# A change to a kernel

A Trainium2 kernel in raw Bass. Each change is traced through the code before it is run; then its result is given, and at the end why.

## The inputs

From the reference program:

~~~python
D_MODEL = 1024
BATCH = 1
SEQ = 512
DEPTH = 2
HEAD_DIM = 64
ATTN_HEADS = 8
ATTN_KV_HEADS = 2
ATTN_GROUP = ATTN_HEADS // ATTN_KV_HEADS
WINDOW = 128
ATTN_BLOCK = 128
ROPE_THETA = 10000.0
RET_HEADS = 4
RET_DK = 64
RET_DV = 64
RET_CHUNK = 128
GLA_HEADS = 4
GLA_DK = 32
GLA_DV = 64
GLA_CHUNK = 64
GLA_GATE_RANK = 16
GLA_GATE_NORMALIZER = 16.0
EPS = 1e-6
ATTN_W = ATTN_HEADS * HEAD_DIM
RET_W = RET_HEADS * RET_DV
GLA_W = GLA_HEADS * GLA_DV
D_MIX = ATTN_W + RET_W + GLA_W
IN_SIZES = (
    ATTN_HEADS * HEAD_DIM, ATTN_KV_HEADS * HEAD_DIM, ATTN_KV_HEADS * HEAD_DIM, ATTN_W,
    RET_HEADS * RET_DK, RET_HEADS * RET_DK, RET_HEADS * RET_DV, RET_W,
    GLA_HEADS * GLA_DK, GLA_HEADS * GLA_DK, GLA_HEADS * GLA_DV, GLA_W,
    GLA_GATE_RANK,
)
D_IN = sum(IN_SIZES)
IN_SPLITS = [int(s) for s in np.cumsum(IN_SIZES)[:-1]]
GRID_W = 64
CTX_LEN = 256
Q_BLOCK = 128
NEG_INF = -1e30
A_Q_HEADS = 8
A_KV_HEADS = 2
A_GROUP = A_Q_HEADS // A_KV_HEADS
B_HEADS = 8
def setup_inputs(seed=0):
    out = dict(first_inputs(seed))
    for name, value in second_inputs(seed + 1).items():
        if name != "x":
            out[name + "_2"] = value
    return out
def setup_inputs(seed=0):
    import zlib
    import numpy as np
    out = dict(_drawn_inputs(seed))
    spreads = {}
    factors = {'b_mod': 2.86,
     'pre_norm_gain': 3.553,
     'post_norm_gain': 6.371,
     'attn_sinks': 8.0,
     'gla_gate_b': 8.0,
     'gla_norm_gain': 8.0,
     'ev_sink_2': 8.0,
     'ev_q_norm_2': 6.237,
     'od_qk_norm_2': 8.0,
     'od_lambda_2': 8.0,
     'od_subln_2': 2.746}
    for name, (base, spread) in spreads.items():
        noise = np.random.default_rng([zlib.crc32(name.encode()), seed]).standard_normal(out[name].shape)
        drawn = base * np.exp(spread * noise) if base else spread * noise
        out[name] = __import__('jax').numpy.asarray(drawn.astype(out[name].dtype))
    for name, factor in factors.items():
        out[name] = (out[name] * factor).astype(out[name].dtype)
    return out
~~~

## The kernel

This version passes the check below. Parts that the changes do not touch are left out, as marked.

~~~python
from contextlib import ExitStack
import math
import numpy as np
import concourse.bass as bass
from concourse import mybir
F32 = mybir.dt.float32
F32R = mybir.dt.float32r
BF16 = mybir.dt.bfloat16
I32 = mybir.dt.int32
U32 = mybir.dt.uint32
ALU = mybir.AluOpType
ACT = mybir.ActivationFunctionType
AX = mybir.AxisListType.X
P = 128
D = 1024
# ... lines 16 to 18 left out
XT = S // P
CT = CTX // P
TOK = S + CTX
DEPTH = 2
EPS = 1e-6
NEG = -1e30
HALF = 512
# ... lines 26 to 35 left out
def _layout(widths):
    at, cols = 0, {}
# ... lines 38 to 45 left out
TWO_COLS, TWO_W = _layout([("window", 2 * P), ("cos64", 4 * 64), ("sin64", 4 * 64), ("cos32", 4 * 32),
# ... lines 47 to 90 left out
        for name, parts in (("cos", cos), ("sin", sin)):
# ... lines 92 to 94 left out
class Signal:
    def __init__(self, sem):
        self.sem, self.planned = sem, 0
    def plan(self, n):
        before = self.planned
        self.planned += n
        return before
class Steps:
    def __init__(self, eng, sem):
        self.eng, self.sem, self.n = eng, sem, 0
# ... lines 105 to 108 left out
    def chain(self, ins):
        self.eng.wait_ge(self.sem, self.mark(ins))
def build(nc, a, out, stop=None):
    with ExitStack() as ctx:
# ... lines 113 to 115 left out
        def at(name, shape, dt, offset):
            assert offset + int(np.prod(shape[1:])) * mybir.dt.size(dt) <= room, (name, offset)
            return nc.alloc_sbuf_tensor_at(name, shape, dt, offset=base + offset)
        def static(name, shape, dt=F32):
            t = at(name, shape, dt, place[0])
            place[0] += (int(np.prod(shape[1:])) * mybir.dt.size(dt) + 31) // 32 * 32
            return t
# ... lines 123 to 130 left out
        def signal(name):
            return Signal(ctx.enter_context(nc.semaphore(name)))
        ps = ctx.enter_context(nc.psum_tensor("ps", [P, 8, HALF], F32))
        X = static("x_tokens", [P, XT + CT, D])
# ... lines 135 to 140 left out
        aux_at = place[0]
        static("aux_room", [P, 3 * 2 * HALF])
        con = static("static_constants", [P, STATIC_W])
        gate_rows_at = place[0]
        gate_rows = static("gate_rows", [P, 4, D])
        mod_cols = static("mod_columns", [P, 8, KT, 2])
        c_raw = static("c_raw", [P, 3, KT])
# ... lines 148 to 155 stand in the diff
        window = static("window_bf16", [P, 2 * P], BF16)
        small_at, SMALL = place[0], 5440
# ... lines 158 to 163 left out
        xn = take("x_normed", [P, XT + CT, D])
        junk = take("square_junk", [P, D])
        h_full = take("h_full", [P, 2, HALF])
        take = region(arena)
        Y = take("y_tokens", [P, XT + CT, D])
        act_t = take("ffn_hidden", [P, 2, 6, TOK], F32R)
        res_junk = at("residual_junk", [P, D], F32, arena + (XT + CT) * D * 4)
        dve_s = act_s = pool_s = None
        load_in = signal("inputs_landed")
# ... lines 173 to 175 left out
        out_landed = signal("out_landed")
        dve_step, act_step, pool_step = signal("dve_step"), signal("act_step"), signal("pool_step")
        units_done = {"act": 0, "pool": 0, "pe": 0}
        phases_done = {"pe": 0, "act": 0, "dve": 0, "pool": 0}
        def phase_end(eng, name):
            phases_done[name] += 1
# ... lines 182 to 190 stand in the diff
        def ring_slot(sp, kind):
            u = len(stream)
            if u >= 4:
                before, n = stream[u - 4]
                sp.wait_ge((w_lo_ready if before == "weight" else mod_unit).sem, n + 1)
# ... lines 196 to 202 left out
        def weights_high(act, k, n):
# ... lines 204 to 209 left out
            act.activation(w_hi[:, i % 2, 0:k * n], w_raw[:, u % 4, 0:k * n], ACT.Copy).then_inc(w_hi_ready.sem, 1)
# ... lines 211 to 230 left out
        class ModJob:
            jobs = turns = 0
            def __init__(self, w, bias, kind, gain, conds, targets, half, col, acc):
                self.k, ModJob.jobs = ModJob.jobs, ModJob.jobs + 1
                self.w, self.bias = w[:, col:col + HALF], bias[col:col + HALF]
                self.kind, self.conds, self.targets, self.half = kind, conds, targets, half
                self.gain = None if gain is None else gain[half * HALF:(half + 1) * HALF]
                self.acc = acc[:, self.k % 2]
                self.turn0 = ModJob.turns
                self.turns = len(conds) if kind == "gate" else 1
                ModJob.turns += self.turns
                turns_before.append(self.turn0)
                self.side_bias = mod_side[self.k % 2].plan(16) + 16
                if gain is not None:
                    self.side_gain = mod_side[2].plan(16) + 16
# ... lines 246 to 315 left out
        class Modulation:
            def __init__(self, jobs):
                self.jobs = jobs
# ... lines 319 to 322 left out
            def vector(self, dve):
                for job in self.jobs:
                    for q in range(4):
                        job.sum(dve, q)
            def tensor(self, pe):
                for job in self.jobs:
                    job.turn(pe)
# ... lines 330 to 332 left out
            def gpsimd(self, pool):
                pass
        sq_ready, ms_ready, rstd_ready, xn_ready = (signal(n) for n in ("squares_ready", "meansq_ready", "rstd_ready", "xn_ready"))
        ht_turned, ht_high, ht_full, ht_low = (signal(n) for n in ("ht_turned", "ht_high", "ht_full", "ht_low"))
        def wait_features(pe, source, kt):
# ... lines 338 to 349 stand in the diff
                self.g0 = ht_turned.plan(len(self.groups))
                for s in (ht_high, ht_low):
                    s.plan(len(self.groups))
# ... lines 353 to 374 stand in the diff
                    if g >= 2:
                        dve.wait_ge(ht_low.sem, self.g0 + g - 1)
# ... lines 377 to 386 stand in the diff
                    pool.wait_ge(ht_full.sem, self.f0 + g + 1)
                    pool.wait_ge(ht_high.sem, self.g0 + g + 1)
                    pool.tensor_tensor(HT[:, 1, kt, tiles[0] * P:tiles[0] * P + n], h_full[:, g % 2, 0:n], hi.bitcast(F32),
                                       ALU.subtract).then_inc(ht_low.sem, 1)
            def tensor(self, pe):
                for g, (kt, r, tiles) in enumerate(self.groups):
                    if g >= 8:
                        pe.wait_ge(ht_full.sem, self.f0 + g - 7)
                    for i, t in enumerate(tiles):
                        if kt == 0:
                            pe.wait_ge(xn_ready.sem, self.x0 + t + 1)
# ... lines 398 to 404 stand in the diff
                self.src = src
                kinds = [range(0, XT), range(XT, tiles)][:1 + (tiles > XT)]
                self.groups = [(kt, kind) for kt in range(KT) for kind in kinds]
                self.g0 = ht_turned.plan(len(self.groups))
                for s in (ht_high, ht_low):
                    s.plan(len(self.groups))
                self.bank_signal, self.bank0 = ht_low, self.g0
            def tensor(self, pe):
                for g, (kt, tiles) in enumerate(self.groups):
                    if g >= 8:
                        pe.wait_ge(ht_low.sem, self.g0 + g - 7)
                    for i, t in enumerate(tiles):
                        ins = pe.transpose(ps[:, g % 8, i * P:(i + 1) * P], self.src(t, kt), ident)
                    ins.then_inc(ht_turned.sem, 1)
            def scalar(self, act):
                for _ in range(2):
                    weights_high(act, *self.prime)
                for g, (kt, tiles) in enumerate(self.groups):
                    n = len(tiles) * P
                    act.wait_ge(ht_turned.sem, self.g0 + g + 1)
                    act.activation(HT[:, 0, kt, tiles[0] * P:tiles[0] * P + n], ps[:, g % 8, 0:n], ACT.Copy).then_inc(ht_high.sem, 1)
            def vector(self, dve):
                for g, (kt, tiles) in enumerate(self.groups):
                    n = len(tiles) * P
                    dve.wait_ge(ht_high.sem, self.g0 + g + 1)
                    dve.tensor_tensor(HT[:, 1, kt, tiles[0] * P:tiles[0] * P + n], ps[:, g % 8, 0:n],
                                      HT[:, 0, kt, tiles[0] * P:tiles[0] * P + n].bitcast(F32), ALU.subtract).then_inc(ht_low.sem, 1)
            def gpsimd(self, pool):
                for _ in range(2):
                    weights_low(pool, *self.prime)
            def sync(self, sp):
                pass
        acc_ready, acc_free = signal("acc_ready"), signal("acc_free")
        class Linear:
            def __init__(self, w, chunks, dst, mods=()):
                self.w, self.chunks, self.dst = w, chunks, dst
                self.mods = list(mods) + [[]] * (len(chunks) - len(mods))
# ... lines 442 to 447 stand in the diff
                eng.wait_ge(acc_free.sem, self.f0 + sum(len(t) for _, _, t in self.chunks[:c + 1]))
# ... lines 449 to 457 left out
            def scalar(self, act):
                before = []
                for c, ((c0, n, tiles), jobs) in enumerate(zip(self.chunks, self.mods)):
                    steps = self.beside["act"].get(c, [])
                    for q in range(4):
# ... lines 463 to 466 left out
                        if q == 1:
                            for job in before:
                                job.keep(act)
                    before = jobs
                for job in before:
# ... lines 472 to 477 stand in the diff
                    for q in range(4):
                        if c or q >= 2:
                            weights_low(pool, 2, n)
                        if q < len(steps):
                            steps[q](pool)
            def tensor(self, pe):
                first = 0
                for (c0, n, tiles), jobs in zip(self.chunks, self.mods):
                    for q in range(4):
                        w = weights_use(pe, 2, n)
                        for i, t in enumerate(tiles, first):
                            if q == 0 and i >= 6:
                                pe.wait_ge(acc_free.sem, self.f0 + i - 5)
# ... lines 491 to 507 left out
            def vector(self, dve):
                i = ready = 0
                for c, ((c0, n, tiles), jobs) in enumerate(zip(self.chunks, self.mods)):
# ... lines 511 to 515 left out
                    for t in tiles:
# ... lines 517 to 520 left out
                            dve.wait_ge(w_used.sem, self.w0 + 4 * (c + 1))
                        dve.tensor_copy(self.dst(t, c0, n), ps[:, i % 6, 0:n]).then_inc(acc_free.sem, 1)
# ... lines 523 to 555 stand in the diff
        s_scored, s_max, s_exp, s_turned, s_kept_a, s_kept_v, s_summed, s_out = (signal("att_" + n) for n in (
            "scored", "max", "exp", "turned", "kept_act", "kept_dve", "summed", "out"))
        class Attention:
            def __init__(self, units, probs, probs_t, stats, neg_sinks=None, sinks=None, neg_lambda=None):
                self.units, self.probs, self.probs_t, self.stats = units, probs, probs_t, stats
                self.neg_sinks, self.sinks, self.neg_lambda = neg_sinks, sinks, neg_lambda
                n = len(units)
                self.b = {s: s.plan(n) for s in (s_scored, s_max, s_exp, s_turned, s_summed, s_out)}
                self.ka = s_kept_a.plan((n + 1) // 2)
                self.kv = s_kept_v.plan(n // 2)
            def wait(self, eng, s, count):
                if count > 0:
                    eng.wait_ge(s.sem, self.b[s] + count)
            def wait_kept(self, eng, u):
                if u >= 0:
                    s, before = ((s_kept_a, self.ka), (s_kept_v, self.kv))[u % 2]
                    eng.wait_ge(s.sem, before + u // 2 + 1)
            def scores(self, u):
                return ps[:, 2 * (u % 2):2 * (u % 2) + 2, :].rearrange("p b n -> p (b n)")
            def tensor(self, pe):
                n = len(self.units)
                for step in range(n + 3):
                    u = step
                    if u < n:
                        un, sc = self.units[u], self.scores(u)
                        self.wait(pe, s_exp, u - 1)
# ... lines 582 to 589 left out
                    if 0 <= u < n:
                        blocks = len(self.units[u]["values"])
                        self.wait(pe, s_exp, u + 1)
# ... lines 593 to 598 left out
                    if 0 <= u < n:
                        vals = self.units[u]["values"]
                        self.wait_kept(pe, u)
                        self.wait(pe, s_out, u - 1)
# ... lines 603 to 606 left out
            def copy_probs(self, eng, act, u, sig):
                w = len(self.units[u]["values"]) * P
                eng.wait_ge(s_turned.sem, self.b[s_turned] + u + 1)
                self.wait(eng, s_summed, u - 1)
# ... lines 611 to 613 left out
            def scalar(self, act):
                n, st = len(self.units), self.stats
                for step in range(n + 2):
                    u = step
                    if u < n:
# ... lines 619 to 624 left out
                        ins = act.activation(self.probs[:, u % 2, 0:w], self.scores(u)[:, 0:w], ACT.Exp, bias=st[:, 1, r:r + 1],
                                             scale=un["scale"], accum_out=st[:, 2, r:r + 1])
# ... lines 627 to 644 left out
                            ins = dve.tensor_scalar(st[:, 1, r:r + 1], st[:, 0, r:r + 1], -un["scale"], self.neg_sinks[:, h:h + 1],
                                                    ALU.mult, ALU.min)
                        else:
                            ins = dve.tensor_scalar(st[:, 1, r:r + 1], st[:, 0, r:r + 1], -un["scale"], None, ALU.mult)
# ... lines 649 to 676 left out
            def gpsimd(self, pool):
                pass
# ... lines 679 to 697 left out
        class Pieces:
            def __init__(self, groups, pool=None):
                self.groups, self.pool = groups, pool
                self.t0 = made.plan(len(groups))
                self.kept = []
                free = 0
                for g in groups:
                    if "mask" in g or free % 2:
                        s = kept_v
                    else:
                        s = kept_a
                    free += "mask" not in g
                    self.kept.append((s, s.plan(1) + 1))
            def tensor(self, pe):
                for g, group in enumerate(self.groups):
# ... lines 713 to 716 left out
                    for op in group["ops"]:
# ... lines 718 to 720 left out
                        else:
                            _, (p0, p1), col, n, pairs = op[:5]
                            first, last = op[5] if len(op) > 5 else (True, True)
# ... lines 724 to 742 left out
                            ins = eng.tensor_scalar(dst, src, group["scale"], None, ALU.mult)
# ... lines 744 to 748 left out
            def vector(self, dve):
                self.keep(dve, kept_v)
            def gpsimd(self, pool):
                if self.pool:
                    self.pool(pool)
            def sync(self, sp):
                pass
        class Work:
            def __init__(self, act=None, dve=None, pool=None, sp=None):
                none = lambda eng: None
                self.scalar, self.vector, self.gpsimd, self.sync = act or none, dve or none, pool or none, sp or none
            def tensor(self, pe):
                pass
        f_silu, f_full, f_high, f_low = (signal("ffn_" + n) for n in ("silu", "full", "high", "low"))
        f_out, f_added = signal("ffn_out_ready"), signal("ffn_out_added")
# ... lines 764 to 774 stand in the diff
                self.b = {s: s.plan(n) for s, n in ((f_silu, GROUPS), (f_full, 2 * GROUPS), (f_high, 2 * GROUPS), (f_low, 2 * GROUPS),
                                                    (f_out, len(self.parts) * 2 * (tiles - 1)), (f_added, len(self.parts) * 2 * tiles))}
                self.w0 = w_used.plan(6 * GROUPS)
# ... lines 778 to 785 left out
            def wait(self, eng, s, n):
                if n > 0:
                    eng.wait_ge(s.sem, self.b[s] + n)
# ... lines 789 to 804 left out
            def split_hidden(self, eng, g, act):
                n, lane = self.T * P, g % 3
                for a in range(2):
                    full = full_t[:, a, 0:n]
                    high, low = (act_t[:, s, 2 * lane + a, 0:n] for s in range(2))
                    self.wait(eng, f_full, 2 * g + a + 1)
                    if act:
                        eng.activation(high, full, ACT.Copy).then_inc(f_high.sem, 1)
                    else:
                        self.wait(eng, f_high, 2 * g + a + 1)
                        eng.tensor_tensor(low, full, high.bitcast(F32), ALU.subtract).then_inc(f_low.sem, 1)
            def scalar(self, act):
                n, before = self.T * P, None
                w, k = self.segs[0][1], len(self.segs)
                for p, part in enumerate(self.parts):
                    for g in part:
# ... lines 821 to 828 left out
                        self.wait(act, f_full, 2 * g)
# ... lines 830 to 832 left out
                        before = g
                    for i in range(2 * len(part)):
                        weights_high(act, 2, HALF)
                        if i == 1:
                            self.split_hidden(act, before, True)
                            before = None
# ... lines 839 to 844 stand in the diff
                    for g in part:
                        if g:
# ... lines 847 to 852 left out
                        before = g
                    for i in range(2 * len(part)):
                        weights_low(pool, 2, HALF)
                        if i == 1:
                            self.split_hidden(pool, before, False)
                            before = None
            def vector(self, dve):
                w, k, i = self.segs[0][1], len(self.segs), 0
                n = self.T * P
                for p, part in enumerate(self.parts):
                    units = self.mod_units(p)
                    for g in part:
# ... lines 865 to 868 left out
                        self.wait(dve, f_silu, g + 1)
                        dve.wait_ge(w_used.sem, self.up_unit[g])
                        self.wait(dve, f_low, 2 * g)
# ... lines 872 to 875 left out
                    for h in range(2):
                        for t in range(self.T):
                            i += 1
                            y = Y[:, t, h * HALF:(h + 1) * HALF]
                            if t < self.T - 1:
                                self.wait(dve, f_out, i - (2 * p + h))
# ... lines 882 to 885 left out
                            else:
                                self.wait(dve, f_added, i - 2 * self.T)
                                ins = dve.tensor_tensor(y, y, ps[:, t, :], ALU.add)
                            ins.then_inc(f_added.sem, 1)
            def tensor(self, pe):
                k, i = len(self.segs), 0
                for p, part in enumerate(self.parts):
                    for g in part:
                        for what, free in ((0, f_silu), (4, f_full)):
                            for half in range(2):
                                w = weights_use(pe, 4, GROUP)
                                if half == 0:
                                    self.wait(pe, free, g if free is f_silu else 2 * g)
# ... lines 899 to 1004 left out
        schedule = []
        def setup_phases():
# ... lines 1007 to 1017 left out
            def sp(eng):
                for dst, src in loads:
                    eng.dma_start(dst, src, allow_slow_non_contiguous=True).then_inc(load_in.sem, 16)
            def act(eng):
                eng.wait_ge(load_in.sem, total)
                for cond, r, raw in ((0, 0, 0), (0, 1, 0), (1, 0, 1), (1, 1, 2)):
                    eng.activation(c_act[:, cond, :, r], c_raw[:, raw, :], ACT.Silu)
            def dve(eng):
# ... lines 1026 to 1030 left out
                eng.wait_ge(load_in.sem, total)
# ... lines 1032 to 1066 left out
            return runs
        def mods_one(l, vectors):
# ... lines 1069 to 1075 stand in the diff
                (gla_gain[:, :], a["gla_norm_gain"][l].partition_broadcast(P)),
            ]
            loaded = load_in.plan(16 * len(small_loads)) + 16 * len(small_loads)
            barrier = len(schedule)
            def sp(eng):
                if barrier:
                    sp_waits_phase(eng, barrier)
                for dst, src in small_loads:
                    eng.dma_start(dst, src, allow_slow_non_contiguous=True).then_inc(load_in.sem, 16)
            def dve(eng):
# ... lines 1086 to 1091 stand in the diff
            gates = mods_one(l, [(2, "gate", a["post_norm_gain"][l], [0])])
            if l == 0:
                ahead = mods_one(1, [(0, "shift", None, [4]), (1, "scale", a["pre_norm_gain"][1], [5])])
# ... lines 1095 to 1098 left out
            def rotate_columns(which, c0, c1, chunk):
                def step(eng):
# ... lines 1101 to 1105 left out
            def silu_columns(c0, n, chunk, t):
                def step(eng):
# ... lines 1108 to 1232 left out
            def dve(eng):
                for t in range(XT):
                    for i, (c0, gc) in enumerate(((RQ, RG), (GQ, GG))):
                        z = P1[:, t, c0:c0 + 256]
                        r = headr[:, 16 * i + 4 * t:16 * i + 4 * t + 4].unsqueeze(2).to_broadcast([P, 4, 64])
# ... lines 1238 to 1243 stand in the diff
            schedule.append(Residual([0] * XT))
        g_ref, g_fac, g_ql, g_kl, g_mm, g_cp = (signal("gla_" + n) for n in ("distance", "factor", "q_level", "k_level", "scored", "placed"))
        class GlaLevels:
            def __init__(self):
                n = len(LEVELS)
                self.b = {s: s.plan(n) for s in (g_ref, g_fac, g_ql, g_kl)}
                self.b[g_mm], self.b[g_cp] = g_mm.plan(n + 1), g_cp.plan(n + 1)
            def wait(self, eng, s, n):
                if n > 0:
                    eng.wait_ge(s.sem, self.b[s] + n)
            def place(self, dve, l):
                mask = c1t("levels")[:, l * P:(l + 1) * P].bitcast(U32).unsqueeze(1).to_broadcast([P, XT, P])
                self.wait(dve, g_mm, l + 1)
                self.wait(dve, g_cp, l)
# ... lines 1258 to 1261 left out
            def vector(self, dve):
# ... lines 1263 to 1265 left out
                for step in range(n + 2):
                    if step < n:
# ... lines 1268 to 1271 left out
                        self.wait(dve, g_fac, step - 1)
# ... lines 1273 to 1275 left out
                    if 0 <= l < n:
                        self.wait(dve, g_fac, l + 1)
                        self.wait(dve, g_mm, l - 1)
# ... lines 1279 to 1282 left out
            def scalar(self, act):
                for l in range(len(LEVELS)):
                    self.wait(act, g_ref, l + 1)
                    self.wait(act, g_ql, l - 1)
                    self.wait(act, g_kl, l - 1)
                    act.activation(g_exp[:, l % 2], g_dist[:, l % 2], ACT.Exp, scale=-1.0 / GATE_NORM).then_inc(g_fac.sem, 1)
            def gpsimd(self, pool):
                for l in range(len(LEVELS)):
                    self.wait(pool, g_fac, l + 1)
                    self.wait(pool, g_mm, l - 1)
                    pool.tensor_tensor(g_k[:, l % 2], gkT[:, :], g_exp[:, l % 2], ALU.mult).then_inc(g_kl.sem, 1)
            def tensor(self, pe):
                n = len(LEVELS)
                for l in range(n + 1):
                    if l < n:
                        self.wait(pe, g_ql, l + 1)
                        self.wait(pe, g_kl, l + 1)
                    self.wait(pe, g_cp, l - 1)
                    q, k = (g_q[:, l % 2], g_k[:, l % 2]) if l < n else (gqT[:, :], gkT[:, :])
                    for h in range(4):
                        rows = slice(32 * h, 32 * h + 32)
                        for t in range(XT):
                            ins = pe.matmul(ps[:, 4 * (l % 2) + h, tok(t)], k[rows, tok(t)], q[rows, tok(t)], start=True, stop=True)
                    ins.then_inc(g_mm.sem, 1)
            def sync(self, sp):
                pass
        con2 = at("constants_two", [P, TWO_W], F32, aux_at)
# ... lines 1310 to 1349 left out
        def tables_phase():
            barrier, loaded = len(schedule), load_in.plan(16) + 16
            def sp(eng):
                sp_waits_phase(eng, barrier)
                eng.dma_start(con2[:, :], a["two"]).then_inc(load_in.sem, 16)
            def dve(eng):
# ... lines 1356 to 1362 stand in the diff
                (qn_col[:, :], a["ev_q_norm_2"][0].rearrange("(k p) -> p k", p=P)),
                (kvn_col[:, :], a["ev_kv_norm_2"][0].rearrange("(p o) -> p o", o=1)),
            ]
            loaded = load_in.plan(16 * len(small_loads)) + 16 * len(small_loads)
            def sp(eng):
                sp_waits_phase(eng, barrier)
                for dst, src in small_loads:
                    eng.dma_start(dst, src, allow_slow_non_contiguous=True).then_inc(load_in.sem, 16)
            def dve(eng):
# ... lines 1372 to 1379 stand in the diff
            schedule.append(Linear(a["ev_w_in_2"][0], [(0, 512, allt), (512, 416, allt), (928, 256, allt)],
                                   lambda t, c0, n: PE_[:, t, c0:c0 + n], [jobs[0:2], jobs[2:4]]))
# ... lines 1382 to 1390 left out
            def sp(eng):
                sp_waits_phase(eng, barrier2)
                eng.dma_start(w_uq[:, :, :], a["ev_w_uq_2"][0].rearrange("(k p) n -> p k n", p=P)).then_inc(load_in.sem, 16)
                eng.dma_start(w_ukv[:, :], a["ev_w_ukv_2"][0]).then_inc(load_in.sem, 16)
# ... lines 1395 to 1408 left out
            def dve(eng):
                eng.wait_ge(load_in.sem, loaded2)
# ... lines 1411 to 1418 left out
            for kv in range(2):
                groups += both(lambda t: PE_[:, t, 512 + 64 * kv:576 + 64 * kv],
                               [(0, 64, lambda c, kv=kv: kaT[0:64, kv, 0, c]), (0, 64, lambda c, kv=kv: kaT[64:P, kv, 1, c])])
                groups += both(lambda t: PE_[:, t, 768 + P * kv:768 + P * (kv + 1)], [(0, P, lambda c, kv=kv: cqT[:, kv, c])],
                               scale=qn_col[:, kv:kv + 1])
# ... lines 1424 to 1449 left out
            for four in range(2):
# ... lines 1451 to 1461 left out
                for t in allt:
                    for i in range(4):
# ... lines 1464 to 1466 left out
                        keys = [(kbT[:, i, c0:c0 + n], c0 if t < XT else 0) for c0, n in spans]
# ... lines 1468 to 1473 stand in the diff
                                   [jobs[0:2], jobs[2:4]]))
            schedule.append(Residual([0] * XT + [1] * CT))
            schedule.append(NormTransposed(True, 2, 3, (4, GROUP)))
            g = lambda i: a["norm_g_2"][1, i]
            jobs = mods_two(1, [(0, "shift", None, [4]), (1, "scale", g(0), [5])], 2, mod_acc_gates)
# ... lines 1479 to 1485 stand in the diff
                (lam_in[:, :, :], a["od_lambda_2"][0].partition_broadcast(P)),
                (sub_gain[:, :], a["od_subln_2"][0].partition_broadcast(P)),
# ... lines 1488 to 1493 stand in the diff
                eng.wait_ge(load_in.sem, loaded)
                eng.tensor_scalar(sub_gain[:, :], sub_gain[:, :], 1.0 - LAM_INIT, None, ALU.mult)
                pairs = lam_in[:, :, :].rearrange("p (a b) d -> p a b d", b=2)
                dve_s.chain(eng.tensor_tensor(lam_prod[:, :, :], pairs[:, :, 0, :], pairs[:, :, 1, :], ALU.mult))
                eng.tensor_reduce(lam_sum[:, :], lam_prod[:, :, :], AX, ALU.add)
            schedule.append(Work(sp=sp, dve=dve))
            schedule.append(Work(act=lambda eng: eng.activation(lam_prod[:, 0, 0:2], lam_sum[:, :], ACT.Exp)))
            def dve(eng):
# ... lines 1502 to 1510 stand in the diff
                                   lambda t, c0, n: PO[:, t, c0:c0 + n], [[job] for job in jobs]))
            linear = schedule[-1]
# ... lines 1513 to 1518 stand in the diff
                    dve_s.chain(eng.tensor_tensor(sq, z, z, ALU.mult))
                    dve_s.chain(eng.tensor_reduce(headsq[:, t * 10 + h0:t * 10 + h1], heads_view(sq, h1 - h0), AX, ALU.add))
                eng.tensor_scalar(headms[:, 0:60], headsq[:, 0:60], 1.0 / 64, EPS, ALU.mult, ALU.add).then_inc(ms_ready.sem, 1)
            def head_rstd(i):
                def step(eng):
                    c = slice(15 * i, 15 * i + 15)
                    eng.wait_ge(ms_ready.sem, m0 + 1)
                    eng.tensor_tensor(headr[:, c], headms[:, c], half64[:, c], ALU.pow).then_inc(rstd_ready.sem, 1)
                return step
            def norm_heads(eng):
                eng.wait_ge(rstd_ready.sem, r0 + 4)
# ... lines 1530 to 1540 left out
            def rotate_diff(c0, chunk):
                def step(eng):
# ... lines 1543 to 1586 left out
            schedule.append(MixTransposed(lambda t, kt: PO[:, t, (kt * P if kt < 4 else 256 + kt * P):(kt * P if kt < 4 else 256 + kt * P) + P], XT))
            schedule.append(Linear(a["od_w_out_2"][0], [(n * HALF, HALF, xt) for n in range(2)], lambda t, c0, n: Y[:, t, c0:c0 + n]))
# ... lines 1589 to 1596 stand in the diff
            marks.append(len(schedule))
        layer_even()
        marks.append(len(schedule))
        layer_odd()
# ... lines 1601 to 1603 left out
        globals()["PHASES"] = [type(p).__name__ for p in schedule if not flows(p)]
        block = ctx.enter_context(nc.Block())
        @block.sync
# ... lines 1607 to 1615 stand in the diff
                phase.tensor(pe)
                if not flows(phase):
# ... lines 1618 to 1635 left out
        def _(pool):
            nonlocal pool_s
            pool_s = Steps(pool, pool_step.sem)
# ... lines 1639 to 1663 left out
~~~

## The check

Each version is built for the chip and then run in the instruction-level simulator with its race detector on. The run must end, and the outputs must be finite and agree with the reference within bounds. A version can fail by a data race, a semaphore race, a deadlock, NaN or inf, wrong values, a read of memory that it has not written, or a refusal by the build. The simulator fills memory that was never written with NaN and refuses most reads of bytes that still belong to an earlier tile.

## Change 1, to the kernel above

~~~diff
--- before.py
+++ after.py
@@ -148,8 +148,8 @@
         c_act = static("c_act", [P, 2, KT, 2])
         mod_bias = static("mod_bias", [P, 2, HALF])
         mod_gain = static("mod_gain", [P, HALF])
-        sumsq = static("sumsq", [P, 8])
-        meansq = static("meansq", [P, 8])
+        sumsq = static("sumsq", [P, 2, 8])
+        meansq = static("meansq", [P, 2, 8])
         rstd = static("rstd", [P, 32])
         minus_half = static("minus_half", [P, 32])
         identb = static("ident_bf16", [P, P], BF16)
@@ -182,9 +182,9 @@
             eng.drain().then_inc(phase_done.sem, 1)
             eng.wait_ge(phase_done.sem, 4 * phases_done[name])
         def flows(phase):
-            return isinstance(phase, (NormTransposed, MixTransposed))
+            return isinstance(phase, (NormTransposed, MixTransposed)) or (isinstance(phase, Residual) and not phase.last)
         def sp_waits_phase(sp, n):
-            assert not flows(schedule[n - 1])
+            assert not (n and flows(schedule[n - 1]))
             sp.wait_ge(phase_done.sem, 4 * sum(not flows(p) for p in schedule[:n]))
         stream = []
         ring = {"weight": [], "mod": []}
@@ -338,12 +338,20 @@
             pe.wait_ge(ht_low.sem, source.g0 + (kt + 1) * len(source.groups) // KT)
         def wait_bank(pe, source, bank):
             pe.wait_ge(source.bank_signal.sem, source.bank0 + len(source.groups) - 8 + bank + 1)
+        x_added = signal("x_added")
+        def row_rstd(pool, which, t, squares):
+            pool.wait_ge(sq_ready.sem, squares)
+            ms = meansq[:, which, t:t + 1]
+            pool_s.chain(pool.tensor_scalar(ms, sumsq[:, which, t:t + 1], 1.0 / D, EPS, ALU.mult, ALU.add))
+            pool.tensor_tensor(rstd[:, 8 * which + t:8 * which + t + 1], ms, minus_half[:, 0:1], ALU.pow).then_inc(rstd_ready.sem, 1)
         class NormTransposed:
-            def __init__(self, with_ctx, shift, scale, prime):
-                self.prime = prime
+            def __init__(self, with_ctx, shift, scale, prime, sp=None):
+                self.prime, self.sp = prime, sp
+                self.before = schedule[-1]
+                self.added = self.before.x0 if isinstance(self.before, Residual) else None
                 self.T = XT + (CT if with_ctx else 0)
                 self.shift, self.scale = shift, scale
-                self.q0, self.m0, self.r0 = sq_ready.plan(self.T), ms_ready.plan(1), rstd_ready.plan(1)
+                self.q0, self.r0 = sq_ready.plan(self.T), rstd_ready.plan(self.T)
                 self.x0 = xn_ready.plan(self.T)
                 kinds = [(0, range(0, XT)), (1, range(XT, XT + CT))][:1 + with_ctx]
                 self.groups = [(kt, r, tiles) for kt in range(KT) for r, tiles in kinds]
@@ -353,22 +361,24 @@
                 self.f0 = ht_full.plan(len(self.groups))
                 self.bank_signal, self.bank0 = ht_full, self.f0
             def scalar(self, act):
-                for t in range(self.T):
-                    if t:
-                        act.wait_ge(sq_ready.sem, self.q0 + t)
-                    act.activation(junk[:, :], X[:, t, :], ACT.Square, accum_out=sumsq[:, t:t + 1]).then_inc(sq_ready.sem, 1)
                 for _ in range(2):
                     weights_high(act, *self.prime)
+                for step in range(self.T + 1):
+                    t = step
+                    if t < self.T:
+                        if self.added is not None and t < self.before.T:
+                            act.wait_ge(x_added.sem, self.added + t + 1)
+                        act.wait_ge(sq_ready.sem, self.q0 + t)
+                        act.activation(junk[:, :], X[:, t, :], ACT.Square, accum_out=sumsq[:, 1, t:t + 1]).then_inc(sq_ready.sem, 1)
+                    t = step - 1
+                    if t >= 0:
+                        act.wait_ge(rstd_ready.sem, self.r0 + t + 1)
+                        act.activation(xn[:, t, :], X[:, t, :], ACT.Copy, scale=rstd[:, 8 + t:9 + t]).then_inc(xn_ready.sem, 1)
                 for g, (kt, r, tiles) in enumerate(self.groups):
                     n = len(tiles) * P
                     act.wait_ge(ht_full.sem, self.f0 + g + 1)
                     act.activation(HT[:, 0, kt, tiles[0] * P:tiles[0] * P + n], h_full[:, g % 2, 0:n], ACT.Copy).then_inc(ht_high.sem, 1)
             def vector(self, dve):
-                dve.wait_ge(sq_ready.sem, self.q0 + self.T)
-                dve.tensor_scalar(meansq[:, 0:self.T], sumsq[:, 0:self.T], 1.0 / D, EPS, ALU.mult, ALU.add).then_inc(ms_ready.sem, 1)
-                dve.wait_ge(rstd_ready.sem, self.r0 + 1)
-                for t in range(self.T):
-                    dve.tensor_scalar(xn[:, t, :], X[:, t, :], rstd[:, t:t + 1], None, ALU.mult).then_inc(xn_ready.sem, 1)
                 for g, (kt, r, tiles) in enumerate(self.groups):
                     n = len(tiles) * P
                     dve.wait_ge(ht_turned.sem, self.g0 + g + 1)
@@ -377,10 +387,10 @@
                     dve.tensor_scalar(h_full[:, g % 2, 0:n], ps[:, g % 8, 0:n], mod_cols[:, self.scale, kt, r:r + 1],
                                       mod_cols[:, self.shift, kt, r:r + 1], ALU.mult, ALU.add).then_inc(ht_full.sem, 1)
             def gpsimd(self, pool):
-                pool.wait_ge(ms_ready.sem, self.m0 + 1)
-                pool.tensor_tensor(rstd[:, 0:self.T], meansq[:, 0:self.T], minus_half[:, 0:self.T], ALU.pow).then_inc(rstd_ready.sem, 1)
                 for _ in range(2):
                     weights_low(pool, *self.prime)
+                for t in range(self.T):
+                    row_rstd(pool, 1, t, self.q0 + t + 1)
                 for g, (kt, r, tiles) in enumerate(self.groups):
                     n = len(tiles) * P
                     hi = HT[:, 0, kt, tiles[0] * P:tiles[0] * P + n]
@@ -398,7 +408,8 @@
                         ins = pe.transpose(ps[:, g % 8, i * P:(i + 1) * P], xn[:, t, kt * P:(kt + 1) * P], ident)
                     ins.then_inc(ht_turned.sem, 1)
             def sync(self, sp):
-                pass
+                if self.sp:
+                    self.sp(sp)
         class MixTransposed:
             prime = (2, HALF)
             def __init__(self, src, tiles):
@@ -442,6 +453,7 @@
                 self.a0 = acc_ready.plan(sum(len(t) - 1 for _, _, t in chunks))
                 self.f0 = acc_free.plan(sum(len(t) for _, _, t in chunks))
                 self.w0 = w_used.plan(4 * len(chunks))
+                self.residual = None
                 self.source = schedule[-1]
                 self.beside = {"dve": {}, "act": {}, "pool": {}}
             def wait_copied(self, eng, c):
@@ -472,6 +484,11 @@
                     job.keep(act)
                 for step in self.beside["act"].get(len(self.chunks), []):
                     step(act)
+                if self.residual:
+                    T = self.residual.T
+                    for t in range(T):
+                        act.wait_ge(acc_free.sem, self.f0 + T + t + 1)
+                        self.residual.square(act, t, res_junk[:, :])
             def gpsimd(self, pool):
                 for c, (c0, n, tiles) in enumerate(self.chunks):
                     steps = self.beside["pool"].get(c, [])
@@ -523,33 +540,32 @@
                         i += 1
         y_gated = signal("y_gated")
         class Residual:
-            def __init__(self, gates):
-                self.gates, self.T = gates, len(gates)
-                self.q0, self.m0, self.r0 = sq_ready.plan(self.T), ms_ready.plan(1), rstd_ready.plan(1)
+            def __init__(self, gates, last=False):
+                self.gates, self.T, self.last = gates, len(gates), last
+                self.q0, self.r0, self.x0 = sq_ready.plan(self.T), rstd_ready.plan(self.T), x_added.plan(self.T)
                 self.y0 = y_gated.plan(self.T)
+                schedule[-1].residual = self
+            def square(self, act, t, junk):
+                if t:
+                    act.wait_ge(sq_ready.sem, self.q0 + t)
+                act.activation(junk, Y[:, t, :], ACT.Square, accum_out=sumsq[:, 0, t:t + 1]).then_inc(sq_ready.sem, 1)
+            def gpsimd(self, pool):
+                for t in range(self.T):
+                    row_rstd(pool, 0, t, self.q0 + t + 1)
+            def vector(self, dve):
+                for step in range(self.T + 1):
+                    t = step
+                    if t < self.T:
+                        dve.tensor_tensor(Y[:, t, :], Y[:, t, :], gate_rows[:, self.gates[t], :], ALU.mult).then_inc(y_gated.sem, 1)
+                    t = step - 1
+                    if t >= 0:
+                        dve.wait_ge(y_gated.sem, self.y0 + t + 1)
+                        dve.wait_ge(rstd_ready.sem, self.r0 + t + 1)
+                        dve.scalar_tensor_tensor(out=X[:, t, :], in0=Y[:, t, :], scalar=rstd[:, t:t + 1], in1=X[:, t, :],
+                                                 op0=ALU.mult, op1=ALU.add).then_inc(x_added.sem, 1)
+            def tensor(self, pe):
+                pass
             def scalar(self, act):
-                for t in range(self.T):
-                    if t:
-                        act.wait_ge(sq_ready.sem, self.q0 + t)
-                    act.activation(res_junk[:, :], Y[:, t, :], ACT.Square, accum_out=sumsq[:, t:t + 1]).then_inc(sq_ready.sem, 1)
-            def gpsimd(self, pool):
-                pool.wait_ge(ms_ready.sem, self.m0 + 1)
-                pool.tensor_tensor(rstd[:, 0:self.T], meansq[:, 0:self.T], minus_half[:, 0:self.T], ALU.pow).then_inc(rstd_ready.sem, 1)
-                for t in range(1, self.T, 3):
-                    pool.wait_ge(y_gated.sem, self.y0 + t + 1)
-                    pool.tensor_tensor(X[:, t, :], X[:, t, :], Y[:, t, :], ALU.add)
-            def vector(self, dve):
-                dve.wait_ge(sq_ready.sem, self.q0 + self.T)
-                dve.tensor_scalar(meansq[:, 0:self.T], sumsq[:, 0:self.T], 1.0 / D, EPS, ALU.mult, ALU.add).then_inc(ms_ready.sem, 1)
-                dve.wait_ge(rstd_ready.sem, self.r0 + 1)
-                for t, g in enumerate(self.gates):
-                    dve.scalar_tensor_tensor(out=Y[:, t, :], in0=Y[:, t, :], scalar=rstd[:, t:t + 1], in1=gate_rows[:, g, :],
-                                             op0=ALU.mult, op1=ALU.mult).then_inc(y_gated.sem, 1)
-                for t in range(self.T):
-                    if t % 3 != 1:
-                        dve.wait_ge(y_gated.sem, self.y0 + t + 1)
-                        dve.tensor_tensor(X[:, t, :], X[:, t, :], Y[:, t, :], ALU.add)
-            def tensor(self, pe):
                 pass
             def sync(self, sp):
                 pass
@@ -764,11 +780,13 @@
         GROUP = 256
         GROUPS = FFN // GROUP
         silu_t = at("ffn_silu", [P, 2, TOK], F32, aux_at)
+        ffn_junk = at("ffn_square_junk", [P, D], F32, aux_at + D * 4)
         full_t = at("ffn_full", [P, 2, TOK], F32, aux_at + 2 * TOK * 4)
         class FeedForward:
             def __init__(self, w_in, w_out, tiles, mods=((), (), (), ())):
                 self.w_in, self.w_out, self.T = w_in, w_out, tiles
                 self.mods = mods
+                self.residual = None
                 self.source = schedule[-1]
                 self.segs = [(0, HALF)] if tiles == XT else [(0, 384), (384, 384)]
                 self.parts = [range(i, min(i + 3, GROUPS)) for i in range(0, GROUPS, 3)]
@@ -839,6 +857,9 @@
                         if i == len(part) + 1:
                             for job in self.mods[p]:
                                 job.keep(act)
+                for t in range(self.T):
+                    self.wait(act, f_added, (2 * len(self.parts) - 1) * self.T + t + 1)
+                    self.residual.square(act, t, ffn_junk[:, :])
             def gpsimd(self, pool):
                 before = None
                 for part in self.parts:
@@ -1069,7 +1090,7 @@
             return mod_jobs(a["w_mod"][l], a["b_mod"][l], vectors, [(0, 0)], mod_acc_aux)
         def mods_two(l, vectors, conds, acc=mod_acc_aux):
             return mod_jobs(a["ada_w_2"][l], a["ada_b_2"][l], vectors, [(1, 0), (1, 1)][:conds], acc)
-        def layer_one(l):
+        def prelude_one(l):
             small_loads = [
                 (sinks[:, :], a["attn_sinks"][l].partition_broadcast(P)), (gate_w[:, :], a["gla_gate_w"][l]),
                 (gate_b[:, :], a["gla_gate_b"][l].rearrange("(p o) -> p o", o=1)),
@@ -1086,6 +1107,7 @@
                 eng.wait_ge(load_in.sem, loaded)
                 eng.tensor_scalar(neg_sinks[:, :], sinks[:, :], -1.0, None, ALU.mult)
             schedule.append(Work(sp=sp, dve=dve))
+        def layer_one(l):
             schedule.append(NormTransposed(False, 4 * l, 4 * l + 1, (2, HALF)))
             starts = [0, 512, 1024, 1536, 2048, 2560, IN1 - 256, IN1]
             chunks = [(c0, c1 - c0, range(XT)) for c0, c1 in zip(starts, starts[1:])]
@@ -1238,6 +1260,7 @@
                         dve_s.chain(eng.tensor_tensor(heads_view(z, 4), heads_view(z, 4), r, ALU.mult))
                         eng.tensor_tensor(z, z, P1[:, t, gc:gc + 256], ALU.mult)
             schedule.append(Work(dve=dve))
+            prelude_one(1) if l == 0 else prelude_even()
             cols = [0, 128, 256, 384, RQ, RQ + 128, GQ, GQ + 128]
             schedule.append(MixTransposed(lambda t, kt: P1[:, t, cols[kt]:cols[kt] + P], XT))
             schedule.append(Linear(a["w_out"][l], [(n * HALF, HALF, range(XT)) for n in range(2)], lambda t, c0, n: Y[:, t, c0:c0 + n]))
@@ -1356,7 +1379,7 @@
                 eng.wait_ge(load_in.sem, loaded)
                 eng.tensor_copy(window[:, :], c2t("window"))
             schedule.append(Work(sp=sp, dve=dve))
-        def layer_even():
+        def prelude_even():
             barrier = len(schedule)
             small_loads = [
                 (sinks[:, :], a["ev_sink_2"][0].partition_broadcast(P)),
@@ -1372,8 +1395,9 @@
                 eng.wait_ge(load_in.sem, loaded)
                 eng.tensor_scalar(neg_sinks[:, :], sinks[:, :], -1.0, None, ALU.mult)
             schedule.append(Work(sp=sp, dve=dve))
+            tables_phase()
+        def layer_even():
             g = lambda i: a["norm_g_2"][0, i]
-            tables_phase()
             schedule.append(NormTransposed(True, 0, 1, (2, HALF)))
             allt = range(XT + CT)
             jobs = mods_two(0, [(2, "gate", g(1), [0, 1]), (3, "shift", None, [2])], 2)
@@ -1468,6 +1492,7 @@
                         units.append(dict(q=qbT[:, i, tok(t)], keys=keys, mask=[], values=[vb[:, b, h * 64:h * 64 + 64] for b in blocks],
                                           scale=96 ** -0.5, sink=None, finish=("plain", PE_[:, t, HALF + h * 64:HALF + h * 64 + 64], None)))
                 schedule.append(Attention(units, probsb, probsb_t, stats))
+            prelude_odd()
             schedule.append(MixTransposed(lambda t, kt: PE_[:, t, kt * P:(kt + 1) * P], XT + CT))
             jobs = mods_two(0, [(4, "scale", g(2), [3]), (5, "gate", g(3), [2, 3])], 2)
             schedule.append(Linear(a["ev_w_out_2"][0], [(n * HALF, HALF, allt) for n in range(2)], lambda t, c0, n: Y[:, t, c0:c0 + n],
@@ -1479,7 +1504,7 @@
             jobs += mods_two(1, [(3, "shift", None, [6]), (4, "scale", g(2), [7])], 1, mod_acc_gates)
             schedule.append(FeedForward(a["ffn_w_in_2"][0], a["ffn_w_out_2"][0], XT + CT, [jobs[2 * p:2 * p + 2] for p in range(4)]))
             schedule.append(Residual([2] * XT + [3] * CT))
-        def layer_odd():
+        def prelude_odd():
             barrier = len(schedule)
             small_loads = [
                 (qk_gain[:, :, :], a["od_qk_norm_2"][0].partition_broadcast(P)),
@@ -1488,6 +1513,7 @@
             ]
             loaded = load_in.plan(16 * len(small_loads)) + 16 * len(small_loads)
             def sp(eng):
+                sp_waits_phase(eng, barrier)
                 for dst, src in small_loads:
                     eng.dma_start(dst, src, allow_slow_non_contiguous=True).then_inc(load_in.sem, 16)
             def dve(eng):
@@ -1502,9 +1528,13 @@
                 dve_s.chain(eng.tensor_tensor(neg_lam[:, :], lam_prod[:, 0, 1:2], lam_prod[:, 0, 0:1], ALU.subtract))
                 eng.tensor_scalar(neg_lam[:, :], neg_lam[:, :], -LAM_INIT, None, ALU.add)
             schedule.append(Work(dve=dve))
+        def layer_odd():
             g = lambda i: a["norm_g_2"][1, i]
-            tables_phase()
-            schedule.append(NormTransposed(True, 4, 5, (2, HALF)))
+            barrier, loaded = len(schedule) - 1, load_in.plan(16) + 16
+            def sp(eng):
+                sp_waits_phase(eng, barrier)
+                eng.dma_start(con2[:, :], a["two"]).then_inc(load_in.sem, 16)
+            schedule.append(NormTransposed(True, 4, 5, (2, HALF), sp))
             allt, xt = range(XT + CT), range(XT)
             jobs = mods_two(1, [(2, "gate", g(1), [0]), (5, "gate", g(3), [2])], 1)
             schedule.append(Linear(a["od_w_in_2"][0], [(0, 512, xt), (512, 256, allt), (768, 512, xt), (1280, 512, allt), (1792, 512, allt)],
@@ -1513,6 +1543,7 @@
             parts = [(t, 0, 10) if t < XT else (t, 8, 10) for t in allt]
             m0, r0 = ms_ready.plan(1), rstd_ready.plan(4)
             def head_squares(eng):
+                eng.wait_ge(load_in.sem, loaded)
                 linear.wait_copied(eng, 1)
                 for i, (t, h0, h1) in enumerate(parts):
                     z, sq = PO[:, t, h0 * 64:h1 * 64], rope_tmp_odd[:, 0:(h1 - h0) * 64]
@@ -1589,8 +1620,9 @@
             schedule.append(Residual([0] * XT))
             schedule.append(NormTransposed(False, 6, 7, (4, GROUP)))
             schedule.append(FeedForward(a["ffn_w_in_2"][1], a["ffn_w_out_2"][1], XT))
-            schedule.append(Residual([2] * XT))
+            schedule.append(Residual([2] * XT, last=True))
         setup_phases()
+        prelude_one(0)
         marks = []
         for l in range(DEPTH):
             layer_one(l)
@@ -1607,9 +1639,10 @@
         def _(sp):
             for i, phase in enumerate(schedule):
                 phase.sync(sp)
-            sp_waits_phase(sp, len(schedule))
-            sp.dma_start(out[0].rearrange("(t p) d -> p t d", p=P), X[:, 0:XT, :]).then_inc(out_landed.sem, 16)
-            sp.wait_ge(out_landed.sem, 16)
+            for t in range(XT):
+                sp.wait_ge(x_added.sem, schedule[-1].x0 + t + 1)
+                sp.dma_start(out[0, t * P:(t + 1) * P, :], X[:, t, :]).then_inc(out_landed.sem, 16)
+            sp.wait_ge(out_landed.sem, 16 * XT)
         @block.tensor
         def _(pe):
             for phase in schedule:
~~~

### Trace

1. Inventory, in diff order.
- `sumsq`, `meansq` become `[P, 2, 8]` (192 B padded total before and after is close; growth is tens of bytes).
- `flows` adds every `Residual` that is not `last`; `sp_waits_phase` tolerates n = 0.
- New signal `x_added` and helper `row_rstd` on Pool.
- `NormTransposed`: squares, mean and rstd per tile; the ScalarE writes `xn`; an optional `sp` hook.
- `Linear` and `FeedForward`: squares of `Y` are taken at the end of their ScalarE stream, into `res_junk` and `ffn_junk`.
- `Residual`: gate multiply, then one fused multiply-add into X, all on DVE.
- `ffn_junk` is at `aux_at + 4096`.
- Preludes move ahead of each layer's output projection; `tables_phase` runs once, in `prelude_even`; `layer_odd` reloads `con2` through the hook and waits in `head_squares`.
- The output leaves as four DMAs.

2. Barrier accounting. `Residual` drops its `phase_end` unless last, and the tensor loop uses the same `flows`. All callers of `sp_waits_phase` need a non-flowing predecessor. `prelude_one(1)` and `prelude_even` follow `Work(dve=dve)`; `tables_phase` follows a `Work`; `prelude_odd` follows `Attention`; `layer_odd` uses `len(schedule) - 1`, so `schedule[n-1]` is the `FeedForward`, since the last entry is `Residual([2] * XT + [3] * CT)`. No assertion fires.

3. `schedule[-1].residual = self`. The predecessors are `Linear` (w_out, ev_w_out, od_w_out) and `FeedForward`, both with the attribute initialised. Both FFNs are followed by a Residual, so `self.residual.square` never meets None at run time. The emission happens after scheduling, so the late assignment is visible.

4. Squares in `Linear`. Chunks are two, each with T tiles. Act waits `f0 + T + t + 1`. For T = 4: t = 0 waits 5, the copy of chunk 1 tile 0; t = 3 waits 8. Chunk 0 copies come earlier in the same DVE stream, and `tensor_copy` posts on completion. Even layer T = 6: 7 to 12. Both halves of `Y[:, t]` are present. `res_junk` is behind Y, at 24576 B past arena; could PE still be transposing old P1 or PE_ bytes there? The accumulators of chunk 0 need every `HT` group, hence all transposes, before `acc_free` moves. Closed.

5. Squares in `FeedForward`. DVE's `i` after part p, half h, tile t is (2p+h)T + t + 1. The last part with h = 1 gives (2·parts − 1)T + t + 1, exactly the wait. `ffn_junk` covers aux bytes 4096 to 8192; `silu_t` covers 0 to 6144 and `full_t` 6144 to 12288. Is anyone still reading those? DVE has consumed `silu_t` before its final adds. Pool's `low` subtract of `full_t` feeds `f_low`, the down matmuls, then the adds. The wait for `f_added` sits behind both. Mod accumulators in the even FFN use `mod_acc_gates`, not aux.

6. Signal `sq_ready`. Only ScalarE increments it. Residual squares take q0+1 .. q0+T, NormTransposed the next T. NormTransposed waits `self.q0 + t` even at t = 0, so the last residual square is complete before `junk`, which may share bytes with `res_junk`, is written. Within `square`, t = 0 has no wait; the previous `sumsq[:, 0, 0]` reader and junk writer lie behind an earlier phase barrier.

7. `row_rstd`. Pool waits for the square, writes `ms`, chains on its own step semaphore, then does pow and increments `rstd_ready`. The Trainium skill's GPSIMD page warns about another core's partitions; here a core reads its own, and the chain waits anyway. The operands are SBUF. Row 0 writes rstd columns 0 to 5, row 1 columns 8 to 13, so a flowing NormTransposed cannot clobber a column DVE still needs. `ms_ready` leaves both classes with its waits; the remaining heads user plans its own count.

8. Residual on DVE. Step 0 gates tile 0; step 1 gates tile 1, then waits `y0+1` and `r0+1` and adds tile 0; step T adds tile T−1. Product Y·gate·rstd + X equals the old formula. The squares of ungated Y completed in the previous phase, before the barrier, so gating in place does not spoil them.

9. Does the flow Residual to NormTransposed race? Act reads `X[:, t]` after `x_added` ≥ x0+t+1. For layer 1 to even, before.T = 4 and tiles 4 and 5 are not updated by that Residual. If `xn` shares the arena start with Y, `xn[:, t]` lies on `Y[:, t]`; it is written after `rstd_ready` r0+t+1, which follows the square, which follows `x_added` t+1, DVE's last read of that tile. For t = 4, 5 Y is unused then. `h_full` is written by DVE after its own Residual stream. PE transposes wait on `xn_ready`, and Residual uses no PSUM.

10. Could this deadlock? Act: primes two weights, then waits `x_added`. DVE needs `rstd_ready` from Pool's Residual part, which comes before Pool's `weights_low`, and needs squares already issued by Act. No arrow goes back. SP: the hook waits for the FFN phase to end, which needs no later weight DMA; the prelude waits are of the same sort.

11. Gate rows. Residual no longer ends in a barrier; could a following Linear's mod job overwrite `gate_rows` early? Act passed `x_added` for every tile, Pool its squares that follow, and DVE waited for `y_gated` of every tile in its own stream. All come after the last gate read.

12. Moved loads. `prelude_one(1)` overwrites sinks, gate weights and gains after every earlier phase of layer 0 ended. `prelude_even` puts `con2` in aux; what follows in layer one is the w_out `Linear` without mods, whose junk is in the arena, so aux survives. `prelude_odd` data must survive the even FFN; those addresses are in lines left out, while the old code already kept them past a NormTransposed.

13. `con2` in the odd layer. The FFN destroys it; the DMA is issued after the FFN phase, including Act's `ffn_junk`. Residual and NormTransposed do not touch aux. `window` is static and keeps its contents. DVE waits `loaded` in `head_squares`. Are `rotate_diff` readers on other engines covered? Their assignment and waits are in the lines left out; a step waiting on later DVE copies or norms would be ordered through that wait. Open, not shown failing. `load_in` has no overlapping load in flight.

14. Output. Each DMA waits its tile's `x_added`; the last count is 64. `last=True` keeps `phase_end` on four engines.

15. Weighing. No printed line yields a failure. The riskiest new access is ScalarE's write of `xn[:, t]` over Y during the flowing Residual, closed by `act.wait_ge(x_added.sem, self.added + t + 1)` ahead of the square. Residual doubt sits on unseen `con2` readers and the homes of the odd prelude's tensors. The forecast is that the check will be passed.

Verdict before the run: it passes the check (chance of passing: 80 in 100).

### Result

The version passed the check.

## Why change 1 passed

A near version failed with a semaphore race:

~~~text
SemaphoreRace: DVE (I-20206) waits for semaphore $100 inputs_landed >= 352, which can be met by SP (I-581) (incremented it to 336), SP (I-582) (incremented it to 352) and also by SP (I-584) (incremented it to 384), SP (I-585) (incremented it to 400): on hardware the wait may pass after either.
~~~

From that version to this one:

~~~diff
--- before.py
+++ after.py
@@ -1506,4 +1506,5 @@
             schedule.append(Residual([2] * XT + [3] * CT))
         def prelude_odd():
+            barrier = len(schedule)
             small_loads = [
                 (qk_gain[:, :, :], a["od_qk_norm_2"][0].partition_broadcast(P)),
@@ -1513,4 +1514,5 @@
             loaded = load_in.plan(16 * len(small_loads)) + 16 * len(small_loads)
             def sp(eng):
+                sp_waits_phase(eng, barrier)
                 for dst, src in small_loads:
                     eng.dma_start(dst, src, allow_slow_non_contiguous=True).then_inc(load_in.sem, 16)
~~~

`prelude_odd()` now stands directly after the last `Attention` and before `MixTransposed`. No weight DMA lies there to hold SP back. Its three loads increment `load_in`, the same semaphore that earlier loads use. The line that keeps this right is `sp_waits_phase(eng, barrier)`: SP issues them only after every counted phase before `barrier` has ended, and so after every earlier `load_in` wait has passed.

The near version lacks that line. Its message names a DVE wait for `inputs_landed` >= 352, met by I-581 and I-582 (336, 352) or by I-584 and I-585 (384, 400). The wait is likely `eng.wait_ge(load_in.sem, loaded2)`, with the `w_uq` and `w_ukv` loads as the intended increments. Three odd loads after 352 give 368, 384 and 400, so I-584 and I-585 are likely the last two.

The rule comes from the message, and the DMA page agrees: two DMAs in flight on one semaphore let a later one's partial increments fill an earlier count.

The old `layer_odd()` also had no wait. What protected it there was likely its place after the output projection and feed-forward weights, where `ring_slot` holds SP on conversions of earlier weights.

On a chip. No chip run of this version is shown, and a pass in the simulator leaves that open.

The trace in hindsight. The forecast was right, but no step decided the place where the near version broke. Step 10 passes over it with "the prelude waits are of the same sort", testing only deadlock. Step 12 asks whether the moved data survive, not which increments meet `loaded2`. Step 13's "no overlapping load in flight" is said of the `con2` reload and cites no line; `sp_waits_phase(eng, barrier)` in that hook supports it.

Step 1 is false: "192 B padded total before and after". The two tensors take 64 B before and 128 B after.

Step 6 is false for the `FeedForward` squares. It says that the previous reader of `sumsq[:, 0, 0]` lies behind a phase barrier, but that reader is Pool's `row_rstd` in the preceding `Residual`, and neither that `Residual` nor the `NormTransposed` after it ends in one. What orders the two is ScalarE's `act.wait_ge(rstd_ready.sem, self.r0 + t + 1)` in that `NormTransposed`, since Pool makes those increments after its `Residual` reads.

Step 12 rests on left-out lines for the odd prelude's addresses, and step 13 for the `con2` readers; the pass settles both for the simulator. Steps 4 and 9 reason about arena sharing partly from unseen placements.

To carry over. When a load phase on a shared DMA semaphore is moved earlier, check what holds the issuing queue until every earlier wait on that semaphore has passed or the increments it counts have landed, especially if weight loads that paced the queue no longer come first.
